# A change to a kernel

A Trainium2 kernel in raw Bass for eight cores. Each change is traced through the code before it is run; then its result is given, and at the end why.

## The inputs

From the reference program:

~~~python
D_MODEL = 1024
BATCH = 8
SEQ = 4096
DEPTH = 1
CHUNK = 64
N_META = 16
HG_DK = 128
HG_DV = 128
HG_HEADS = D_MODEL // HG_DK
HG_WIDTH = HG_HEADS * HG_DK
SUB = 16
POOL_WINDOWS = (2, 4, 8, 16)
POOL_GROUPS = 4
POOL_WIDTH = D_MODEL // 2
POOL_GC = POOL_WIDTH // POOL_GROUPS
D_FF = -(-8 * D_MODEL // (3 * 256)) * 256
EPS = 1e-6
IN_COLS = 4 * HG_WIDTH + POOL_WIDTH + 2 * D_MODEL
SPLIT_IDX = (HG_WIDTH, 2 * HG_WIDTH, 3 * HG_WIDTH, 4 * HG_WIDTH,
             4 * HG_WIDTH + POOL_WIDTH, 4 * HG_WIDTH + POOL_WIDTH + D_MODEL)
kernel_name = "hgrn2_pool_gated_hybrid_block"
def setup_inputs(seed: int = 0) -> dict:
    key = jax.random.key(seed)
    ks = jax.random.split(key, 16)
    f32 = jnp.float32
    def w(k, shape, fan_in):
        return jax.random.normal(k, shape, f32) * (fan_in ** -0.5)
    def gain(k, shape):
        return 1.0 + 0.05 * jax.random.normal(k, shape, f32)
    return {
        "x": jax.random.normal(ks[0], (BATCH, SEQ, D_MODEL), f32),
        "meta_tokens": jax.random.normal(ks[1], (N_META, D_MODEL), f32),
        "lb_logits": 0.1 * jax.random.normal(ks[2], (DEPTH + 1, HG_WIDTH), f32),
        "norm_mix_g": gain(ks[3], (DEPTH, D_MODEL)),
        "w_in": w(ks[4], (DEPTH, D_MODEL, IN_COLS), D_MODEL),
        "hg_norm_g": gain(ks[5], (DEPTH, HG_WIDTH)),
        "w_pool_grp": w(ks[6], (DEPTH, POOL_GROUPS, POOL_GC, POOL_GC), POOL_GC),
        "pool_scale": 1.0 + 0.1 * jax.random.normal(ks[7], (DEPTH, POOL_WIDTH), f32),
        "w_br_hgrn": w(ks[8], (DEPTH, HG_WIDTH, D_MODEL), HG_WIDTH),
        "w_br_pool": w(ks[9], (DEPTH, POOL_WIDTH, D_MODEL), POOL_WIDTH),
        "w_out": w(ks[10], (DEPTH, D_MODEL, D_MODEL), D_MODEL),
        "norm_ffn_g": gain(ks[11], (DEPTH, D_MODEL)),
        "w_ffn_gate": w(ks[12], (DEPTH, D_MODEL, D_FF), D_MODEL),
        "w_ffn_up": w(ks[13], (DEPTH, D_MODEL, D_FF), D_MODEL),
        "w_ffn_down": w(ks[14], (DEPTH, D_FF, D_MODEL), D_FF),
        "final_norm_g": gain(ks[15], (D_MODEL,)),
    }
~~~

## The kernel

This version passes the check below. Parts that the changes do not touch are left out, as marked.

~~~python
import numpy as np
import concourse.bass as bass
import concourse.mybir as mybir
from concourse.bass_utils import run_bass_kernel_spmd
from contextlib import ExitStack
F32 = mybir.dt.float32
BF16 = mybir.dt.bfloat16
AF = mybir.ActivationFunctionType
ALU = mybir.AluOpType
D = 1024
SEQ = 4096
NMETA = 16
TT = SEQ + NMETA
NTF = 496
NTM = 452
SIZES = [NTF] + [NTM] * 8
NT = len(SIZES)
OFFS = [sum(SIZES[:i]) for i in range(NT)]
DFF = 2816
NFC = DFF // 128
EPS = 1e-6
UW = 1024
NEXTRA = 7
NSLOT = 14
NAHEAD = 6
NDENSE = 5
LAG = 8
LANDING = 10.0
POOL_FROM = 2
MARGIN = 0.8
LOAD_US = 2.3
NH = 3
C_MASK, C_WC = 0, 256
C_TOT = C_WC + 64
CB_TOT = 128
P_G1, P_G2, P_G3, P_GHG, P_PSC, P_L0, P_L1 = 0, 8, 16, 24, 32, 36, 44
P_TOT = 52
def wunits():
    u = []
    for hf in range(2):
        for i in range(4):
            u.append((f"WI{hf}{i}", "in", i * 256, 2048 + hf * 512, 2, 512))
    for g in range(4):
        u.append((f"WXP{g}", "in", 0, 4096 + g * 128, 8, 128))
    u.append(("WGRP", "grp", 0, 0, 4, 128))
    for h in range(8):
        u.append((f"WF{h}", "in", 0, 1024 + h * 128, 8, 128))
        u.append((f"WQ{h}", "in", 0, h * 128, 8, 128))
        u.append((f"WOG{h}", "in", 0, 3072 + h * 128, 8, 128))
    for j in range(8):
        u.append((f"WGB{j}", "in", 0, 5632 + j * 128, 8, 128))
        u.append((f"WBP{j}", "brp", 0, j * 128, 4, 128))
        u.append((f"WGA{j}", "in", 0, 4608 + j * 128, 8, 128))
        u.append((f"WBH{j}", "brh", 0, j * 128, 8, 128))
    for j in range(8):
        u.append((f"WO{j}", "out", 0, j * 128, 8, 128))
    for fc in range(NFC):
        u.append((f"WG{fc}", "fg", 0, fc * 128, 8, 128))
        u.append((f"WU{fc}", "fu", 0, fc * 128, 8, 128))
    for j in range(8):
        for i, nk in enumerate((8, 8, 6)):
            u.append((f"WD{j}{i}", "fd", i * 1024, j * 128, nk, 128))
    return u
WU = wunits()
NU = len(WU)
UIDX = {u[0]: i for i, u in enumerate(WU)}
UNITS = {"XP": "WXP{}", "F": "WF{}", "Q": "WQ{}", "OG": "WOG{}", "GB": "WGB{}", "BP": "WBP{}", "GA": "WGA{}",
         "BH": "WBH{}", "OP": "WO{}", "FG": "WG{}", "FU": "WU{}"}
DENSE = ("XP", "GP", "F", "Q", "OG", "V", "GB", "BP", "GA", "BH", "OP", "FG", "FU", "D")
NORM_MM = {("N1", 0), ("N1", 1), ("N1", 2), ("N2", 0), ("N2", 1), ("N3", 0)}
LAST = NT - 1
X1_AFTER, X2_AFTER = ("O", 0, 5), ("FU", 0, 15)
def units_of(kind, i):
    if kind == "V":
        return [f"WI{i}{k}" for k in range(4)]
    if kind == "GP":
        return ["WGRP"]
    if kind == "D":
        return [f"WD{i % 24 // 3}{i % 3}"]
    return [UNITS[kind].format(i)] if kind in UNITS else []
def norm_groups(kind, t):
    if kind == "N3" and t == LAST:
        return 16
    return 8 if (kind, t) in NORM_MM else 1
def norm_base(kind, t):
    return sum(norm_groups(kind, u) for u in range(t))
def split(kind, t):
    return (kind, t) in (("N1", 0), ("N2", 0), ("N3", LAST))
def down_order():
    return (0, 1, 3, 4, 2, 5) + tuple(range(6, 24))
def groups_in_banks(kind, t, i):
    return [(kind, t, 4 * i + k) for k in range(4)] if kind in ("V", "GP") else [(kind, t, i)]
READER = {"F": "th", "Q": "qs", "OG": "thg", "V": "vc", "XP": "xc", "GP": "yc", "GB": "tb", "BP": "mb", "GA": "ta", "BH": "ma",
          "OP": "res", "FG": "sl", "FU": "ac", "N1": "lN1", "N2": "lN2", "N3": "lN3"}
def reader(kind, t, i):
    return ("dd", t, i // 3) if kind == "D" else (READER[kind], t, 0 if kind[0] == "N" else i)
def pe_time(kind, t, i):
    n = SIZES[t]
    col = n / 2400.0 + 0.0025
    if kind == "V":
        return 32 * 0.216
    if kind in ("BP", "GP"):
        return 4 * col
    if kind == "D":
        return (8, 8, 6)[i % 3] * col * (0.5 if t == LAST else 1.0)
    if kind in ("KA", "O"):
        return 0.45
    if kind == "P":
        return 0.23
    if kind == "PN":
        return col
    if kind in ("N1", "N2", "N3"):
        return col * (1 if norm_groups(kind, t) > 1 else 2)
    return 8 * col
def back(kind, t, i, n, per=8):
    at = per * t + i - n
    return [(kind, at // per, at % per)] if at >= 0 else []
def all_of(kind, t, n=8):
    return [(kind, t, k) for k in range(n)]
def planned(kind, t, i):
    if kind == "th":
# ... lines 122 to 142 left out
    if kind == "xc":
        return "a", 0.55, 3.0, "", [("XP", t, i)] + ([("pl", t, i - 1), ("hl", t, i - 1)] if i else all_of("dp", t) if t else [])
    if kind == "yc":
        return "a", 0.65, 1.0, "", [("GP", t, 0)]
    if kind in ("tb", "ta"):
# ... lines 148 to 152 left out
    if kind in ("lN1", "lN2", "lN3"):
# ... lines 154 to 156 left out
    if kind in ("rN1", "rN2", "rN3"):
        return "a", 0.58, 1.0, "e", [("l" + kind[1:], t, i)]
    if kind in ("qN1", "qN2", "qN3"):
# ... lines 160 to 180 left out
        return "v", 0.7, 4.0, "", [("rs", t, i), ("osb", t, i)] + ([("BH", t - 1, 7)] if t else [])
    if kind == "mb":
        return "v", 0.63, 2.5, "", [("tb", t, i), ("BP", t, i)]
    if kind == "ma":
        return "v", 0.63, 2.5, "", [("ta", t, i), ("BH", t, i), ("mb", t, i)]
    if kind == "mx":
        return ("v", 0.65, 3.0, "", [("ma", t, i)]) if t < POOL_FROM else ("p", 1.15, 2.0, "", [("ma", t, i)])
    if kind == "res":
        return "v", 0.63, 2.5, "", [("OP", t, i)]
    if kind == "win":
        g = (0, 0, 1, 1, 1, 2, 2, 2, 2, 3, 3, 3, 3, 3)[i]
        k = i - (0, 2, 5, 9)[g]
        if k == 0:
            before = ([("hl", t - 1, g)] if t else []) + ([("pl", t, g - 1)] if g else all_of("dp", t) if t else [])
        else:
            before = [("win", t, i - 1), ("xc", t, g)]
        return "p" if t >= POOL_FROM else "v", (0.2 if k == 0 else 1.0 if t >= POOL_FROM else 0.6), 5.0, "", before
    if kind == "hl":
        return "p" if t >= POOL_FROM else "v", 0.2, 5.0, "", [("xc", t, i), ("win", t, (1, 4, 8, 13)[i])]
    if kind == "pl":
        return "v", 0.65 if t else 1.0, 4.0, "", [("win", t, (1, 4, 8, 13)[i]), ("xc", t, i)] + ([("BP", t - 1, 7)] if t else [])
    if kind == "u":
        return "v", 0.69, 6.0, "", [("rN1", t, 0)] + ([("GA", t - 1, 7)] if t else [])
    if kind == "u2":
        return "v", 0.69, 7.0, "", [("rN2", t, 0)] + ([("FU", t - 1, NFC - 1)] if t else [])
    if kind == "ac":
        if (t, i) == (0, 0):
            return "v", 0.63, 2.5, "", [("sl", 0, 0), ("FU", 0, 0), ("F", 1, 0), ("V", 1, 0), ("Q", 1, 0)]
        return "v", 0.63, 2.5, "", [("sl", t, i), ("FU", t, i)] + (all_of("D", t - 1, 24) if t and i == 0 else back("ac", t, i, 1, NFC))
    if kind == "dd":
        return "v", 0.62, 2.5, "", [("D", t, 3 * i + 2)]
    if kind == "fin":
        return "v", 0.69, 4.0 if t == LAST else 25.0, "", [("rN3", t, i // 8)]
    k = kind[1:]
    chunk = 4 * (i // 7) + (0, 1, 0, 2, 0, 3, 0)[i % 7]
    there = [("X", t, 0)] if k == "N1" else [("res", t, chunk)] if k == "N2" else [("dd", t, chunk)]
    return "p", 1.0 if i % 7 in (0, 1, 3, 5) else 1.15, 5.0, "", there + (back(kind, t, i, 1, 14) if i else [])
class Plan:
    LAT = 0.2
    def __init__(self):
        self.steps, self.start, self.done, self.now = [], {}, {}, 8.0
        self.missing, self.follow, self.info = {}, {}, {}
        self.ready = {"a": [], "v": [], "p": []}
        self.free = {"a": 0.0, "v": 0.0, "p": 0.0}
        self.table, self.hold = "t", False
        self.pending, self.summed, self.last_norm = [], [], []
        self.bank, self.before, self.held, self.at = {}, {}, {}, 0
        self.mm_left = sum(norm_groups(*x) for x in NORM_MM)
        self.units, self.landed = [], 0.0
    def expect(self, kind, t, i, more=()):
        key = (kind, t, i)
        eng, dur, slack, table, before = planned(kind, t, i)
        there = max([self.now] + [self.done.get(x, 0.0) for x in before])
        before = [x for x in list(before) + list(more) if x not in self.done]
        self.info[key] = (eng, dur, slack, table)
        self.missing[key] = [set(before), there]
        for x in before:
            self.follow.setdefault(x, []).append(key)
        if not before:
            self.ready[eng].append((there, key))
    def finish(self, key, end):
        self.done[key] = end
        own = self.info[key][0] if key in self.info else None
        for f in self.follow.pop(key, ()):
            m = self.missing[f]
            m[0].discard(key)
            m[1] = max(m[1], end + (0.05 if own == self.info[f][0] else self.LAT + 0.1))
            if not m[0]:
                self.ready[self.info[f][0]].append((m[1], f))
    def pick(self, eng, limit):
        now = self.free[eng]
        if not self.ready[eng]:
            return None
        now = max(now, min(r for r, _ in self.ready[eng]))
        while now <= limit:
            best = None
            for r, key in self.ready[eng]:
                if r <= now:
                    _, _, slack, table = self.info[key]
                    due, cost = r + slack, 0.0
                    if table and table != self.table and eng == "a":
                        if due - 1.5 + (2.5 if self.hold else 0.0) > now:
                            continue
                        cost = 1.3
                    if best is None or (due + cost, key) < best[0]:
                        best = ((due + cost, key), r, key, cost)
            if best:
                return now, best
            now = now + 0.1
        return None
    def run(self, limit):
        while True:
            first = None
            for eng in "avp":
                p = self.pick(eng, limit)
                if p and p[0] <= limit and (first is None or p[0] < first[0]):
                    first = (p[0], eng, p[1])
            if first is None:
                return
            now, eng, (_, r, key, cost) = first
            _, dur, _, table = self.info[key]
            self.ready[eng].remove((r, key))
            if eng == "a" and table:
                self.table = table
                self.hold = key[0] == "ln" or (self.hold and key[0] != "eb")
            self.start[key] = now
            self.free[eng] = now + dur + cost + 0.05
            self.finish(key, now + dur + cost)
    def inputs(self, kind, t, i, banks=True):
        if kind in ("XP", "F", "Q", "OG", "GB", "GA"):
            need = all_of("u", t)
        elif kind == "V":
            need = all_of("u", t)
        elif kind == "GP":
            need = all_of("pl", t, 4)
        elif kind == "KA":
            need = [("kb", t, i), ("qq", t, i)] + back("osb", t, i, 1)
        elif kind == "P":
            need = [("mk", t, i)] + [("vc", t, 4 * (i // 4) + k) for k in range(4)]
        elif kind == "O":
            need = [("ch", t, 5 * i + 3)]
        elif kind == "PN":
            need = [("sq", t, i)] + back("rl", t, i, 1)
        elif kind == "BP":
            need = all_of("yc", t, 4)
        elif kind == "BH":
            need = all_of("go", t)
        elif kind == "OP":
            need = all_of("mx", t)
        elif kind in ("FG", "FU"):
            need = all_of("u2", t)
        elif kind == "D":
            need = all_of("ac", t, (8, 16, NFC)[i % 3])
        elif norm_groups(kind, t) > 1:
            need = [("q" + kind, t, i)]
        else:
            need = [("s" + kind, t, 13)]
        need = list(need)
        if not banks:
            return need
        if kind in DENSE and not (kind == "D" and i % 3):
            n = 4 if self.mm_left else NDENSE
            for k in range(len(groups_in_banks(kind, t, i))):
                b = self.held.get((self.at + k) % n)
                if b:
                    need.append(reader(*b))
        elif (kind, t) in NORM_MM and i == 0 and 4 in self.held:
            need.append(reader(*self.held[4]))
        elif kind == "PN" or (kind[0] == "N" and (kind, t) not in NORM_MM and i % 8 == 0):
            if self.held.get(5):
                need.append(self.held[5])
        return need
    def when(self, step, margin, banks=True):
        need = self.inputs(*step, banks)
        if any(x not in self.done for x in need):
            return None
        return max([self.done[x] for x in need] + [0.0]) + self.LAT + (margin if need else 0.0)
    def ready_by_now(self, step, margin):
        self.run(self.now)
        w = self.when(step, margin, step[0] not in DENSE)
        return w is not None and w <= self.now
    def place(self, kind, t, i, margin=0.0):
        step = (kind, t, i)
        limit = self.now
        self.run(limit)
        while self.when(step, margin) is None:
            limit += 0.5
            assert limit < self.now + 200, (step, [x for x in self.inputs(*step) if x not in self.done])
            self.run(limit)
        begin = max(self.now, self.when(step, margin))
        for u in units_of(kind, i) if t == 0 else ():
            n = len(self.units)
            self.landed = max(self.landed + LOAD_US, self.units[n - NSLOT - NEXTRA] + 4.0 if n >= NSLOT + NEXTRA else 14.0)
            begin = max(begin, self.landed)
            self.units.append(None)
        self.now = end = begin + pe_time(kind, t, i)
        self.units = [end if x is None else x for x in self.units]
        self.start[step] = begin
        self.steps.append(step)
        self.claim(kind, t, i)
        self.finish(step, end)
        if step == X1_AFTER:
            self.finish(("X", 1, 0), end + 36.0)
        elif step == X2_AFTER:
            self.finish(("X", 2, 0), end + 40.0)
    def claim(self, kind, t, i):
        if kind in DENSE:
            n = 4 if self.mm_left else NDENSE
            if kind == "D" and i % 3:
                self.bank[kind, t, i] = self.bank[kind, t, i - i % 3]
                return
            for key in groups_in_banks(kind, t, i):
                b = self.at % n
                self.at = b + 1
                self.bank[key], self.before[key], self.held[b] = b, self.held.get(b), key
        elif kind == "PN":
            self.held[5] = ("rl", t, i)
        elif kind in ("N1", "N2", "N3"):
            if (kind, t) in NORM_MM:
                self.mm_left -= 1
                if i == 0:
                    self.before[kind, t, 0] = self.held.get(4)
                self.held[4] = (kind, t, 0)
            else:
                self.held[5] = ("l" + kind, t, i // 8)
    def norms_due(self):
        for t in range(NH, NT):
            if ("X", t, 0) not in self.done and ("fin", t - NH, 7) in self.done:
                self.finish(("X", t, 0), self.done["fin", t - NH, 7] + 32.0)
        while self.pending and self.ready_by_now(self.pending[0], MARGIN):
            self.place(*self.pending.pop(0))
    def put(self, kind, t, i):
        self.norms_due()
        self.place(kind, t, i)
    def norm(self, kind, t):
        groups = norm_groups(kind, t)
        if groups == 1:
            for k in range(14):
                self.expect("s" + kind, t, k, self.summed if k == 0 else self.last_norm if k in (6, 13) else ())
            self.summed = [("s" + kind, t, 13)]
# ... lines 401 to 409 left out
    def flush(self, kind, t):
        while any(x[:2] == (kind, t) for x in self.pending):
            self.place(*self.pending.pop(0))
# ... lines 413 to 426 left out
    def feed_forward(self, t):
        for k in range(8):
            self.expect("u2", t, k)
        for k in range(NFC):
            self.expect("sl", t, k)
            self.expect("ac", t, k)
        for k in range(16 if t == LAST else 8):
            self.expect("dd", t, k)
            self.expect("fin", t, k)
def merge(p, t):
    for j in range(8):
        for kind in ("GB", "BP", "GA", "BH"):
            p.put(kind, t, j)
def make_plan():
# ... lines 441 to 447 left out
    p.flush("N1", 0)
    for k, i in (("XP", 0), ("F", 0), ("V", 0), ("XP", 1), ("Q", 0), ("OG", 0), ("XP", 2), ("KA", 0), ("V", 1), ("XP", 3), ("P", 0), ("F", 1), ("GP", 0),
                 ("Q", 1), ("OG", 1), ("O", 0), ("F", 2), ("PN", 0), ("KA", 1), ("Q", 2), ("P", 1), ("OG", 2)):
        p.put(k, 0, i)
# ... lines 452 to 470 left out
    for m in range(1, NT + 1):
# ... lines 472 to 486 left out
        def fill(k):
            for _ in range(k):
                if not work:
                    return
                if work[0] == ("FG", m - 1, 0):
                    p.flush("N2", m - 1)
                p.put(*work.pop(0))
        def chain(kind, i, least=0, keep=0):
            fill(least)
            while work and not p.ready_by_now((kind, m, i), MARGIN) and work[0] != ("FG", m - 1, 0):
                fill(1)
            while len(work) > keep and not p.ready_by_now((kind, m, i), MARGIN) and (work[0] != ("FG", m - 1, 0) or p.ready_by_now(work[0], MARGIN)):
                fill(1)
            p.put(kind, m, i)
        if m < NT:
# ... lines 502 to 521 left out
            for g in range(4):
                chain("XP", g, (0, 2, 2, 3)[g])
            fill(max(len(work) - 9, 0))
            chain("GP", 0, 0, 3)
            fill(len(work))
            if m >= 2:
                p.flush("N3", m - 2)
# ... lines 529 to 531 left out
        else:
            fill(len(work))
            p.flush("N3", m - 2)
    p.norm("N3", LAST)
# ... lines 536 to 538 left out
    p.flush("N3", LAST)
    p.run(p.now + 50.0)
    return p
PLAN = make_plan()
STEPS, END, BEGIN, BANK, BEFORE = PLAN.steps, PLAN.done, PLAN.start, PLAN.bank, PLAN.before
NORMS = []
# ... lines 545 to 547 left out
AHEAD = (("F", 1, 0), ("V", 1, 0), ("Q", 1, 0))
def unit_slots():
    order, slot, before, held = [], {}, {}, {}
    ring, extra, ahead = 0, 0, 0
    for kind, t, i in STEPS:
# ... lines 553 to 569 left out
UORDER, SLOT, USED_BEFORE = unit_slots()
LOADS = {}
# ... lines 572 to 575 left out
def by_time(items):
    return [x[1] for x in sorted(items, key=lambda x: x[0])]
def norm_end(kind, t, half=0):
    return END[kind, t, norm_groups(kind, t) - 1 if t < LAST or kind != "N3" else 8 * half + 7]
def planned_on(eng):
    return [(BEGIN[key], key) for key, info in PLAN.info.items() if info[0] == eng]
def act_order():
    o = planned_on("a")
    for k in range(4):
        o.append((k * 0.01, ("x0", 0, 2 * k + 1)))
    o.append((norm_end("N1", 0) + 2.0, ("lb", 0, 0)))
    o.append((norm_end("N1", 0) + 2.5, ("lnc", 0, 0)))
    for k in range(2):
        o.append((END["fin", LAST, 8 * k + 7] + 0.5, ("st", LAST, k)))
    return by_time(o)
def dve_order():
    o = planned_on("v")
    for i in range(3):
        o.append((norm_end("N1", 0) + 1.9 + 0.01 * i, ("ident", 0, i)))
    for i in range(5):
        o.append(((norm_end("N1", 0) + 1.95 if i < 2 else norm_end("N1", 0) + 2.3) + 0.01 * i, ("const", 0, i)))
    o.append((0.0, ("ones", 0, 0)))
    return by_time(o)
FIRST = [key for key, _ in UORDER if key[1] == 0]
def first_issues():
    out = []
    for n, key in enumerate(FIRST):
        prev = USED_BEFORE[key]
        at = END[prev[:3]] + 3.0 if prev else 0.2 * n
        out.append(max(at, out[-1] + 0.01) if out else 0.0)
    return out
ISSUE = first_issues()
def pool_order():
    o = planned_on("p") + [(0.1, ("clear", 0, 0))]
    for n in range(len(FIRST)):
        o.append((ISSUE[n], ("load", 0, n)))
    return by_time(o)
def sp_order():
    o = []
    def at(time, *step):
        o.append((time, step))
# ... lines 617 to 620 left out
    for n, key in enumerate(FIRST):
        when = ISSUE[n + LAG] if n + LAG < len(FIRST) else 1e9
        if key[0] in ("FG", "FU", "D"):
            when = min(when, ISSUE[n] + LANDING)
# ... lines 625 to 640 left out
    def __init__(self, t, off, n, bf16=False):
        self.t, self.off, self.n, self.half = t, off, n, bf16
    def ap(self, a=0, b=None, p=128):
        b = self.n if b is None else b
        assert 0 <= a < b <= self.n, (a, b, self.n)
        if self.half:
            return self.t[0:p, self.off + a // 2:self.off + b // 2].bitcast(BF16)
        return self.t[0:p, self.off + a:self.off + b]
    def sub(self, a, n):
        assert a + n <= self.n
        return Buf(self.t, self.off + a, n)
class Arena:
    def __init__(self, t, size):
        self.t, self.size, self.pos = t, size, 0
    def alloc(self, n):
        at = self.pos
        self.pos += n + (n % 2)
        assert self.pos <= self.size, (self.pos, self.size)
        return Buf(self.t, at, n)
def build_nc():
    nc = bass.Bass("TRN2", target_bir_lowering=False)
    def din(name, shape):
        return nc.dram_tensor(name, list(shape), F32, kind="ExternalInput").ap()
# ... lines 664 to 668 left out
    wsc = nc.dram_tensor("wsc", [NU, 128, UW], BF16, kind="Internal").ap()
    outT = nc.dram_tensor("outT", [D, SEQ], F32, kind="ExternalOutput").ap()
    FSZ = 26008
    BSZ = 39696
    with ExitStack() as es:
        fa_t = es.enter_context(nc.sbuf_tensor("fa", [128, FSZ], F32))
        ba_t = es.enter_context(nc.sbuf_tensor("ba", [128, BSZ], BF16))
        wr_t = es.enter_context(nc.sbuf_tensor("wr", [128, NSLOT * UW], BF16))
        psa = es.enter_context(nc.psum_tensor("psa", [128, 4096], F32))
        ps = [psa[:, i * 512:(i + 1) * 512] for i in range(8)]
        def sem(name):
            return es.enter_context(nc.semaphore("s_" + name))
# ... lines 681 to 705 left out
        FA, BA = Arena(fa_t, FSZ), Arena(ba_t, BSZ)
        KA_, P_, O_, PN_, NB_ = 6, 7, 6, 5, 4
        HBLK = [FA.alloc(8 * (NTM if i else NTF)) for i in range(NH)]
        H = [[b.sub(k * (b.n // 8), b.n // 8) for k in range(8)] for b in HBLK]
        QW = 256 + 3 * (NTF // 4)
        CF = FA.alloc(C_TOT)
        PRM = FA.alloc(P_TOT)
        LBV = FA.alloc(8 * 4)
        GHH = FA.alloc(8)
        PSCW = FA.alloc(4)
        LNC = FA.alloc(8)
        HS = []
        for i in range(3):
            blk = FA.alloc(4 * NTF)
            HS.append(dict(blk=blk, qs=blk.sub(0, NTF), th=blk.sub(NTF, NTF), en=blk.sub(2 * NTF, NTF), eb=blk.sub(3 * NTF, NTF),
                           QI=BA.alloc(QW), Kb=BA.alloc(NTF)))
        KA = [BA.alloc(4 * 256) for _ in range(2)]
        CLEARS = len(set(SIZES)) * 5 + 3 + 24 + 1
        GTA = [HS[2]["qs"], HS[2]["th"]]
        GTB = [HS[2]["en"], HS[2]["eb"]]
        THG = [FA.alloc(NTF) for _ in range(3)]
        XPW = 16 + NTF
        OSB = [FA.alloc(NTF) for _ in range(2)]
        RS = [FA.alloc(NTF) for _ in range(2)]
        XP, SA, SB = (HS[2]["blk"].sub(i * XPW, XPW) for i in range(3))
        SG = [FA.alloc(NTF) for _ in range(2)]
        RSTD = [FA.alloc(NTF) for _ in range(3)]
        HALO = FA.alloc(64)
        TST = [FA.alloc(128) for _ in range(8)]
        TCH = FA.alloc(3 * 128)
        DPREV = [FA.alloc(1) for _ in range(8)]
        U = [BA.alloc(NTF) for _ in range(8)]
        U2 = [BA.alloc(NTF) for _ in range(8)]
        ACT = [BA.alloc(NTF) for _ in range(NFC)]
        V = BA.alloc(4 * 1024)
        MIX = [Buf(fa_t, HS[0]["blk"].off + j * NTF // 2, NTF, True) for j in range(8)]
        GO = [BA.alloc(NTF) for _ in range(8)]
        YP = [BA.alloc(NTF) for _ in range(4)]
        S123 = [BA.alloc(3 * 128) for _ in range(2)]
        SQ = [BA.alloc(NTF) for _ in range(4)]
        SQA, SQB = FA.alloc(NTF), FA.alloc(NTF)
        SBF = [[BA.alloc(128) for _ in range(8)] for _ in range(2)]
        ONESB = BA.alloc(128)
        RM = {n: (ACT[NFC - 1] if n == NTF and n not in SIZES[1:] else BA.alloc(n)) for n in sorted(set(SIZES))}
        WSLOT = [Buf(wr_t, i * UW, UW) for i in range(NSLOT)] + [Buf(fa_t, HBLK[2].off + i * UW // 2, UW, True) for i in range(NEXTRA)]
        WSLOT += [Buf(ba_t, ACT[0].off + i * UW, UW) for i in range(NAHEAD)]
        IDENT = HBLK[1].sub(0, CB_TOT)
        NRST = {"N1": RSTD[0], "N2": RSTD[1], "N3": RSTD[2]}
        def low(t):
            return NMETA if t == 0 else 0
        def head_set(h):
            return HS[(h + 1) % 3]
        def cols(kind, t, i):
            if t == LAST and kind in ("D", "N3"):
                n = SIZES[t] // 2
                return (n, 2 * n) if i >= (24 if kind == "D" else 8) else (0, n)
            return (low(t) if kind != "N1" else 0, SIZES[t])
        def unit_done(kind, t, i, k):
            if kind == "V":
                return v_mm, 14 * t + 7 * i + (k + 1 if k < 3 else 7)
            if kind == "D":
                return dn_mm, 24 * t + down_rank(t, i) + 1
            if kind in ("FG", "FU"):
                return {"FG": fg_mm, "FU": fu_mm}[kind], NFC * t + i + 1
            if kind == "GP":
                return gp_mm, 4 * t + 4
            if kind == "XP":
                return xp_mm, 4 * t + i + 1
            return {"F": f_mm, "Q": q_mm, "OG": og_mm, "GB": gb_mm, "BP": bp_mm, "GA": ga_mm, "BH": bh_mm, "OP": op_mm}[kind], 8 * t + i + 1
        def down_rank(t, i):
            return 24 * (i // 24) + down_order().index(i % 24)
        def evicted(kind, t, i):
            if kind in ("FG", "FU"):
                return {"FG": sl_ok, "FU": ac_ok}[kind], NFC * t + i + 1
            if kind in ("XP", "GP"):
                return {"XP": xc_ok, "GP": yc_ok}[kind], 4 * t + i + 1
            if kind == "D":
                return dd_ok, 8 * t + i // 3 + 1
            if kind in n_mm:
                return nl_ok[kind], t + 1
            return {"F": th_ok, "Q": qs_ok, "OG": thg_ok, "V": vc_ok, "GB": tb_ok, "BP": mb_ok, "GA": ta_ok, "BH": ma_ok, "OP": res_ok}[kind], 8 * t + i + 1
        def norm_before(kind, t, half=0):
            at = NORMS.index((kind, t, half))
            return NORMS[at - 1] if at else None
        def norm_done(kind, t, half):
            return norm_base(kind, t) + (norm_groups(kind, t) if (kind, t) != ("N3", LAST) else 8 * half + 8)
        def squares_before(kind, t, k, odd):
            n = 0
            for u in range(t + 1):
                g = norm_groups(kind, u)
                if g == 1:
                    continue
                last = g if u < t else k + 1
                n += sum(1 for x in range(last) if (x % 2 if split(kind, u) else 0) == odd)
            return n
        def sum_count(kind, t):
            return sum(1 for u in range(t + 1) if norm_groups(kind, u) == 1)
        def tensor_program(e):
            def unit(kind, t, i, k=0):
                key = (kind, t, i, k)
                if (kind, t, i) in AHEAD:
                    e.wait_ge(ahead_in, 16 * NAHEAD)
                    return WSLOT[SLOT[key]]
                e.wait_ge(w_in["v" if t == 0 else "w", SLOT[key]], 16 * LOADS[key])
                return WSLOT[SLOT[key]]
            def bank(kind, t, i):
                b = BEFORE[kind, t, i]
                if b:
                    e.wait_ge(*evicted(*b))
                return ps[BANK[kind, t, i]]
            def project(out, w, src, a, b, start=True, stop=True):
                last = None
                for k, s in enumerate(src):
                    last = e.matmul(out[:, 0:b - a], lhsT=w.ap(k * 128, (k + 1) * 128), rhs=s.ap(a, b), start=start and k == 0, stop=stop and k == len(src) - 1)
                return last
            for kind, t, i in STEPS:
                n, lo, c = SIZES[t], low(t), SIZES[t] // 4
                n8 = 8 * t + i + 1
                if kind in ("F", "Q", "OG", "XP"):
                    if (kind, i) == ("F" if t else "XP", 0):
                        e.wait_ge(u_ok, 8 * t + 8)
                    out = bank(kind, t, i)
                    done = {"F": f_mm, "Q": q_mm, "OG": og_mm, "XP": xp_mm}[kind]
                    project(out, unit(kind, t, i), U, 0, n).then_inc(done, 1)
                elif kind == "V":
                    for k in range(4):
                        w = unit(kind, t, i, k)
                        for ci in range(4):
                            if k == 0:
                                bank("V", t, 4 * i + ci)
                            out = ps[BANK["V", t, 4 * i + ci]]
                            e.matmul(out[0:c, 0:512], lhsT=U[2 * k].ap(ci * c, (ci + 1) * c), rhs=w.ap(0, 512), start=k == 0, stop=False)
                            mm = e.matmul(out[0:c, 0:512], lhsT=U[2 * k + 1].ap(ci * c, (ci + 1) * c), rhs=w.ap(512, 1024), start=False, stop=k == 3)
                            if k == 3 or ci == 3:
                                mm.then_inc(v_mm, 1)
                elif kind == "GP":
                    w = unit(kind, t, i)
                    e.wait_ge(pl_ok, 4 * t + 4)
                    for g in range(4):
                        out = bank("GP", t, g)
                        e.matmul(out[:, 0:n], lhsT=w.ap(g * 128, (g + 1) * 128), rhs=YP[g].ap(0, n), start=True, stop=True).then_inc(gp_mm, 1)
                elif kind == "KA":
                    s = head_set(i)
                    q = s["QI"]
                    e.wait_ge(kb_ok, n8)
                    e.wait_ge(qq_ok, n8)
                    if n8 > 1:
                        e.wait_ge(osb_ok, n8 - 1)
                    else:
                        e.wait_ge(ident_ok, 3)
                        e.wait_ge(clear_ok, CLEARS)
                    for k in range(4):
                        step = 128 + k * c
                        rhs = q.t[0:128, q.off:q.off + 2 * step].rearrange("p (k s) -> p k s", k=2)[:, :, 0:128] if k else q.ap(0, 256)
                        mm = e.matmul(ps[KA_ + k // 2][0:c, (k % 2) * 256:(k % 2) * 256 + 256], lhsT=s["Kb"].ap(k * c, (k + 1) * c), rhs=rhs, start=True, stop=True)
                    mm.then_inc(ka_mm, 1)
                elif kind == "P":
                    ka = KA[i % 2]
                    e.wait_ge(mk_ok, n8)
                    if i % 4 == 0:
                        e.wait_ge(vc_ok, 8 * t + 4 * (i // 4) + 4)
                    for k in range(4):
                        vo = k * 1024 + i * 128
                        mm = e.matmul(ps[P_][:, k * 128:(k + 1) * 128], lhsT=ka.ap(k * 256, k * 256 + 128, p=c), rhs=V.ap(vo, vo + 128, p=c), start=True, stop=True)
                    mm.then_inc(p_mm, 1)
                elif kind == "O":
                    ka, st, qi = KA[i % 2], S123[i % 2], head_set(i)["QI"]
                    e.wait_ge(ch_ok, 5 * (n8 - 1) + 4)
                    for k in range(4):
                        vo = k * 1024 + i * 128
                        out = ps[O_][:, k * c:(k + 1) * c]
                        e.matmul(out, lhsT=V.ap(vo, vo + 128, p=c), rhs=ka.ap(k * 256 + 128, k * 256 + 128 + c, p=c), start=True, stop=False)
                        before = SBF[t % 2][i].ap() if k == 0 else st.ap((k - 1) * 128, k * 128)
                        mm = e.matmul(out, lhsT=before, rhs=qi.ap(128 + k * c, 128 + (k + 1) * c), start=False, stop=True)
                    mm.then_inc(o_mm, 1)
                elif kind == "PN":
                    e.wait_ge(sq_ok, n8)
                    if n8 > 1:
                        e.wait_ge(rl_ok, n8 - 1)
                    b = last_norm_in_bank5(t, i)
                    if b:
                        e.wait_ge(nl_ok[b[0]], b[1] + 1 + b[2])
                    e.matmul(ps[PN_][:, 0:n], lhsT=ONESB.ap(), rhs=SQ[2 + i % 2].ap(0, n), start=True, stop=True).then_inc(pn_mm, 1)
                elif kind in ("GB", "GA"):
                    out = bank(kind, t, i)
                    project(out, unit(kind, t, i), U, lo, n).then_inc({"GB": gb_mm, "GA": ga_mm}[kind], 1)
                elif kind == "BP":
                    if i == 0:
                        e.wait_ge(yc_ok, 4 * t + 4)
                    out = bank(kind, t, i)
                    project(out, unit(kind, t, i), YP, lo, n).then_inc(bp_mm, 1)
                elif kind == "BH":
                    if i == 0:
                        e.wait_ge(go_ok, 8 * t + 8)
                    out = bank(kind, t, i)
                    project(out, unit(kind, t, i), GO, lo, n).then_inc(bh_mm, 1)
                elif kind == "OP":
                    if i == 0:
                        e.wait_ge(mx_ok, 8 * t + 8)
                    out = bank(kind, t, i)
                    project(out, unit(kind, t, i), MIX, lo, n).then_inc(op_mm, 1)
                elif kind in ("FG", "FU"):
                    if (kind, i) == ("FG", 0):
                        e.wait_ge(u2_ok, 8 * t + 8)
                    out = bank(kind, t, i)
                    project(out, unit(kind, t, i), U2, lo, n).then_inc({"FG": fg_mm, "FU": fu_mm}[kind], 1)
                elif kind == "D":
                    a, b = cols(kind, t, i)
                    r = i % 3
                    k0, nk = 8 * r, (8, 8, 6)[r]
                    out = bank(kind, t, i) if r == 0 else ps[BANK[kind, t, i]]
                    if i < 3:
                        e.wait_ge(ac_ok, NFC * t + k0 + nk)
                    project(out, unit(kind, t, i), ACT[k0:k0 + nk], a, b, start=r == 0, stop=r == 2).then_inc(dn_mm, 1)
                elif (kind, t) in NORM_MM or (kind, t) == ("N3", LAST):
                    a, b = cols(kind, t, i)
                    half, k = i // 8, i % 8
                    out = ps[PN_ if t == LAST else NB_]
                    if i == 0 and BEFORE.get((kind, t, 0)):
                        e.wait_ge(*evicted(*BEFORE[kind, t, 0]))
                    if t == LAST and k == 0:
                        e.wait_ge(nl_ok["N3"], t + half)
                        e.wait_ge(nl_ok["N2"], t + 1)
                        e.wait_ge(rl_ok, 8 * t + 8)
                    if split(kind, t) and i % 2:
                        e.wait_ge(dq_ok[kind], squares_before(kind, t, i, 1))
                    else:
                        e.wait_ge(aq_ok[kind], squares_before(kind, t, i, 0))
                    if (kind, t, i) == ("N1", 0, 0):
                        e.wait_ge(const_ok, 1)
                    e.matmul(out[:, 0:b - a], lhsT=ONESB.ap(), rhs=square_buffer(kind, t, k).ap(0, b - a), start=k == 0, stop=k == 7).then_inc(n_mm[kind], 1)
                else:
                    e.wait_ge(ps_ok[kind], 14 * sum_count(kind, t))
# ... lines 939 to 941 left out
                    elif b:
                        e.wait_ge(nl_ok[b[0]], b[1] + 1)
                    e.matmul(ps[PN_][:, 0:n], lhsT=ONESB.ap(), rhs=SQ[0].ap(0, n), start=True, stop=False)
                    e.matmul(ps[PN_][:, 0:n], lhsT=ONESB.ap(), rhs=SQ[1].ap(0, n), start=False, stop=True).then_inc(n_mm[kind], 1)
        bank5 = [x for x in STEPS if x[0] == "PN" or (x[0] in n_mm and x[:2] not in NORM_MM and x[:2] != ("N3", LAST))]
        def last_in_bank5(kind, t):
            at = bank5.index((kind, t, 0))
            return bank5[at - 1] if at else None
        def last_norm_in_bank5(t, h):
            at = bank5.index(("PN", t, h))
            return bank5[at - 1] if at and bank5[at - 1][0] != "PN" else None
        def square_buffer(kind, t, k):
            return SQ[k % 4] if (kind, t) == ("N1", 0) else SQ[k % 2]
        def square_free(kind, t, i):
            back = 4 if (kind, t) == ("N1", 0) else 2
            half, k = i // 8, i % 8
            if k >= back:
                return n_mm[kind], norm_base(kind, t) + i - back + 1
            b = norm_before(kind, t, half)
            return (n_mm[b[0]], norm_done(*b)) if b else None
        def set_free(e, t, h):
            if h >= 3:
                e.wait_ge(dp_ok, 8 * t + h - 2)
            elif h == 0 and t:
                e.wait_ge(dp_ok, 8 * t - 1)
            elif h == 1 and t:
                e.wait_ge(mx_ok, 8 * t)
            elif h == 1:
                e.wait_ge(pl_ok, 4)
                e.wait_ge(hl_ok, 4)
            elif h == 2 and t:
                e.wait_ge(op_mm, 8 * t)
        def scalar_program(e):
            for kind, t, i in act_order():
# ... lines 976 to 978 left out
                if kind == "th":
                    set_free(e, t, i)
                    e.wait_ge(f_mm, n8)
                    e.activation(out=s["th"].ap(0, n), in_=ps[BANK["F", t, i]][:, 0:n], func=AF.Tanh, scale=0.5).then_inc(th_ok, 1)
                elif kind == "qs":
                    e.wait_ge(q_mm, n8)
                    e.activation(out=s["qs"].ap(0, n), in_=ps[BANK["Q", t, i]][:, 0:n], func=AF.Silu).then_inc(qs_ok, 1)
                elif kind == "thg":
                    if n8 > 3:
                        e.wait_ge(osb_ok, n8 - 3)
                    e.wait_ge(og_mm, n8)
                    e.activation(out=THG[i % 3].ap(0, n), in_=ps[BANK["OG", t, i]][:, 0:n], func=AF.Tanh, scale=0.5).then_inc(thg_ok, 1)
                elif kind == "ln":
                    e.wait_ge(th_ok, n8)
# ... lines 993 to 999 left out
                elif kind == "sq":
                    e.wait_ge(o_mm, n8)
                    if n8 > 2:
                        e.wait_ge(pn_mm, n8 - 2)
                    e.activation(out=SQ[2 + i % 2].ap(0, n), in_=ps[O_][:, 0:n], func=AF.Square).then_inc(sq_ok, 1)
                elif kind == "rl":
                    e.wait_ge(pn_mm, n8)
                    if n8 > 2:
                        e.wait_ge(go_ok, n8 - 2)
                    e.activation(out=RS[i % 2].ap(0, n), in_=ps[PN_][:, 0:n], func=AF.Ln, scale=1.0 / 128, bias=EPS).then_inc(rl_ok, 1)
                elif kind == "rs":
                    e.wait_ge(rl_ok, n8)
                    e.activation(out=RS[i % 2].ap(0, n), in_=RS[i % 2].ap(0, n), func=AF.Exp, scale=-0.5).then_inc(rs_ok, 1)
                elif kind == "vc":
                    vo = (i % 4) * 1024 + (i // 4) * 512
                    e.wait_ge(v_mm, 14 * t + 7 * (i // 4) + 4 + i % 4)
                    if t and i == 0:
                        e.wait_ge(o_mm, 8 * t)
                    e.activation(out=V.ap(vo, vo + 512, p=c), in_=ps[BANK["V", t, i]][0:c, 0:512], func=AF.Copy).then_inc(vc_ok, 1)
                elif kind == "xc":
                    e.wait_ge(xp_mm, 4 * t + i + 1)
# ... lines 1021 to 1023 left out
                    elif t:
                        e.wait_ge(dp_ok, 8 * t + 8)
                    e.activation(out=XP.ap(16, 16 + n), in_=ps[BANK["XP", t, i]][:, 0:n], func=AF.Copy).then_inc(xc_ok, 1)
                elif kind == "yc":
                    e.wait_ge(gp_mm, 4 * t + i + 1)
                    e.activation(out=YP[i].ap(0, n), in_=ps[BANK["GP", t, i]][:, 0:n], func=AF.Identity, scale=PSCW.ap(i, i + 1)).then_inc(yc_ok, 1)
                elif kind in ("tb", "ta"):
                    gate, mm, stage, done = (GTB, gb_mm, "GB", tb_ok) if kind == "tb" else (GTA, ga_mm, "GA", ta_ok)
                    if kind == "tb" and i >= 2:
                        e.wait_ge(mx_ok, n8 - 2)
# ... lines 1034 to 1037 left out
                    e.wait_ge(mm, n8)
                    e.activation(out=gate[i % 2].ap(lo, n), in_=ps[BANK[stage, t, i]][:, 0:n - lo], func=AF.Tanh, scale=0.5).then_inc(done, 1)
                elif kind == "sl":
                    if t or i >= 2:
                        e.wait_ge(ac_ok, NFC * t + i - 1)
                    e.wait_ge(fg_mm, NFC * t + i + 1)
                    e.activation(out=SG[i % 2].ap(lo, n), in_=ps[BANK["FG", t, i]][:, 0:n - lo], func=AF.Silu).then_inc(sl_ok, 1)
                elif kind[0] == "l" and kind[1:] in n_mm:
                    k = kind[1:]
                    a, b = cols(k, t, 8 * i)
                    e.wait_ge(n_mm[k], norm_done(k, t, i))
                    if t and i == 0:
                        e.wait_ge({"N1": u_ok, "N2": u2_ok, "N3": fin_ok}[k], 8 * t)
                    b5 = ps[NB_ if (k, t) in NORM_MM else PN_]
                    e.activation(out=norm_rows(k, i).ap(0, b - a), in_=b5[:, 0:b - a], func=AF.Ln, scale=1.0 / D, bias=EPS).then_inc(nl_ok[k], 1)
                elif kind[0] == "r" and kind[1:] in n_mm:
# ... lines 1054 to 1084 left out
        def norm_rows(k, half):
            return RSTD[0] if half else NRST[k]
        def store_of(t, k0, k1, a, b):
            blk = HBLK[t % NH]
            src = blk.ap().rearrange("p (kc n) -> p kc n", kc=8)[:, k0:k1, a:b]
            dst = outT[k0 * 128:k1 * 128, OFFS[t] + a - NMETA:OFFS[t] + b - NMETA].rearrange("(kc p) n -> p kc n", p=128)
            return dst, src
        def times_two(e, t, h, n):
            s = head_set(h)
            e.wait_ge(qs_ok, 8 * t + h + 1)
            e.wait_ge(eb_ok, 8 * t + h + 1)
            e.tensor_tensor(out=s["QI"].ap(128, 128 + n), in0=s["qs"].ap(0, n), in1=s["eb"].ap(0, n), op=ALU.mult).then_inc(qq_ok, 1)
        def window(e, t, i):
# ... lines 1098 to 1100 left out
            if k == 0:
# ... lines 1102 to 1107 left out
                else:
                    e.wait_ge(clear_ok, CLEARS)
                e.tensor_copy(out=XP.ap(0, 16), in_=HALO.ap(g * 16, (g + 1) * 16)).then_inc(win_ok, 1)
                return
            src = (XP, SA, SB, SA)[k - 1]
            dst = (SA, SB, SA, SB)[k - 1]
            sh = 1 << (k - 1)
# ... lines 1115 to 1119 left out
        def halo_out(e, t, g):
            n = SIZES[t]
            e.wait_ge(xc_ok, 4 * t + g + 1)
            e.wait_ge(win_ok, 14 * t + (1, 3, 6, 10)[g])
            e.tensor_copy(out=HALO.ap(g * 16, (g + 1) * 16), in_=XP.ap(n, n + 16)).then_inc(hl_ok, 1)
        def mix(e, t, j, n, lo):
            e.wait_ge(ma_ok, 8 * t + j + 1)
            e.tensor_tensor(out=MIX[j].ap(lo, n), in0=GTA[j % 2].ap(lo, n), in1=GTB[j % 2].ap(lo, n), op=ALU.add).then_inc(mx_ok, 1)
        def vector_program(e):
            for kind, t, i in dve_order():
# ... lines 1130 to 1149 left out
                elif kind == "ch":
# ... lines 1151 to 1163 left out
                    dec = s["eb"].sub(q * c - 1, 1) if q else DPREV[h]
                    e.scalar_tensor_tensor(out=chain[q + 1].ap(), in0=chain[q].ap(), scalar=dec.ap(), in1=ps[P_][:, q * 128:(q + 1) * 128],
                                           op0=ALU.mult, op1=ALU.add).then_inc(ch_ok, 1)
                elif kind == "osb":
                    e.wait_ge(thg_ok, n8)
                    e.wait_ge(sq_ok, n8)
                    e.scalar_tensor_tensor(out=OSB[i % 2].ap(0, n), in0=THG[i % 3].ap(0, n), scalar=1.0, in1=ps[O_][:, 0:n], op0=ALU.add, op1=ALU.mult).then_inc(osb_ok, 1)
                elif kind == "so":
                    e.wait_ge(ch_ok, 5 * n8)
# ... lines 1173 to 1181 left out
                elif kind in ("mb", "ma"):
                    gate, ready, mm, stage, done = (GTB, tb_ok, bp_mm, "BP", mb_ok) if kind == "mb" else (GTA, ta_ok, bh_mm, "BH", ma_ok)
                    g = gate[i % 2]
                    e.wait_ge(ready, n8)
                    e.wait_ge(mm, n8)
                    e.scalar_tensor_tensor(out=g.ap(lo, n), in0=g.ap(lo, n), scalar=1.0, in1=ps[BANK[stage, t, i]][:, 0:n - lo], op0=ALU.add, op1=ALU.mult).then_inc(done, 1)
                elif kind == "mx":
                    mix(e, t, i, n, lo)
                elif kind == "res":
                    h = H[t % NH][i]
                    e.wait_ge(op_mm, n8)
                    e.scalar_tensor_tensor(out=h.ap(lo, n), in0=ps[BANK["OP", t, i]][:, 0:n - lo], scalar=0.5, in1=h.ap(lo, n), op0=ALU.mult, op1=ALU.add).then_inc(res_ok, 1)
                elif kind == "win":
                    window(e, t, i)
                elif kind == "hl":
                    halo_out(e, t, i)
                elif kind == "pl":
# ... lines 1199 to 1202 left out
                    if t and i == 0:
                        e.wait_ge(bp_mm, 8 * t)
                    pooled = e.scalar_tensor_tensor(out=YP[i].ap(0, n), in0=XP.ap(16, end), scalar=-float(w), in1=sw.ap(16, end), op0=ALU.mult, op1=ALU.add)
                    if t:
                        pooled.then_inc(pl_ok, 1)
# ... lines 1208 to 1210 left out
                    e.wait_ge(const_ok, 9 + 2 * i + 2)
                    e.scalar_tensor_tensor(out=YP[i].ap(0, 16), in0=XP.ap(16, 32), scalar=-float(w), in1=SQA.ap(0, 16), op0=ALU.mult, op1=ALU.add).then_inc(pl_ok, 1)
                elif kind == "u":
                    if i == 0:
# ... lines 1215 to 1228 left out
                elif kind == "ac":
# ... lines 1230 to 1233 left out
                    elif i == 0:
                        e.wait_ge(f_mm, 8 + 1)
                        e.wait_ge(v_mm, 14 + 7)
                        e.wait_ge(q_mm, 8 + 1)
                    e.tensor_tensor(out=ACT[i].ap(lo, n), in0=ps[BANK["FU", t, i]][:, 0:n - lo], in1=SG[i % 2].ap(lo, n), op=ALU.mult).then_inc(ac_ok, 1)
                elif kind == "dd":
                    a, b = cols("D", t, 3 * i)
                    h = H[t % NH][i % 8]
                    e.wait_ge(dn_mm, 24 * t + down_rank(t, 3 * i + 2) + 1)
                    e.tensor_tensor(out=h.ap(a, b), in0=ps[BANK["D", t, 3 * i]][:, 0:b - a], in1=h.ap(a, b), op=ALU.add).then_inc(dd_ok, 1)
                elif kind == "fin":
                    a, b = cols("N3", t, i)
# ... lines 1246 to 1265 left out
                elif kind == "ones":
                    e.memset(ONESB.ap(), 1.0).then_inc(const_ok, 1)
                elif kind == "ident":
                    e.wait_ge(cst_in[2], 16)
# ... lines 1270 to 1285 left out
        def pool_program(e):
            names, summed = dict(UORDER), None
            for kind, t, i in pool_order():
# ... lines 1289 to 1301 left out
                elif kind == "clear":
# ... lines 1303 to 1311 left out
                    e.memset(HALO.ap(), 0.0).then_inc(clear_ok, 1)
                    e.wait_ge(clear_ok, len(widths))
                    for m in widths:
                        for k in range(4):
# ... lines 1316 to 1410 left out
            def _(e):
                tensor_program(e)
            @block.scalar
            def _(e):
                scalar_program(e)
            @block.vector
            def _(e):
                vector_program(e)
            @block.gpsimd
            def _(e):
                pool_program(e)
            @block.sync
            def _(e):
                sync_program(e)
    return nc
def make_consts():
    cf = np.zeros((128, C_TOT), np.float32)
    cfb = np.zeros((128, CB_TOT), np.float32)
    cfb[:, 0:128] = np.eye(128, dtype=np.float32)
    s = np.arange(128)[:, None]
    t = np.arange(128)[None, :]
    cf[:, C_MASK:C_MASK + 128] = 1.0
    cf[:, C_MASK + 128:C_MASK + 256] = (s <= t).astype(np.float32)
    for g in range(4):
        w = 2 << g
        cf[:, C_WC + g * 16:C_WC + (g + 1) * 16] = (w / np.minimum(np.arange(16) + 1, w)).astype(np.float32)[None, :]
    return cf, cfb
def fm(v, n):
    return np.ascontiguousarray(np.asarray(v, np.float32).reshape(n, 128).T)
_NC_CACHE = {}
# ... lines 1441 to 1476 left out
~~~

## The check

Each version is built for the chip and then run in the instruction-level simulator with its race detector on. The run must end, and the outputs must be finite and agree with the reference within bounds. A version can fail by a data race, a semaphore race, a deadlock, NaN or inf, wrong values, a read of memory that it has not written, or a refusal by the build. The simulator fills memory that was never written with NaN and refuses most reads of bytes that still belong to an earlier tile. The race detector takes semaphore waits and drains, with what follows from them, as order. Queue order serves between TensorE's matmuls and transposes, except in the row-tile case below; on another engine it does not order a compute instruction's write after an earlier compute instruction's read, whatever the distance. It also counts as data races, when nothing orders them, two engines on one PSUM bank and 32-partition quadrant, reads included; two matmuls from different row tiles of one tiling mode into one bank and quadrant; and two Pool instructions in which different Q7 cores both read or both write the same 16 partitions, the cores being counted from each operand's start partition. A wait on an engine's compute instruction covers its earlier compute instructions. Most reads of SBUF or PSUM bytes last written under another tensor's name are refused, padding included.

## Change 1, to the kernel above

~~~diff
--- before.py
+++ after.py
@@ -69,6 +69,7 @@
 DENSE = ("XP", "GP", "F", "Q", "OG", "V", "GB", "BP", "GA", "BH", "OP", "FG", "FU", "D")
 NORM_MM = {("N1", 0), ("N1", 1), ("N1", 2), ("N2", 0), ("N2", 1), ("N3", 0)}
 LAST = NT - 1
+MM_SINGLES = 8 * len(NORM_MM)
 X1_AFTER, X2_AFTER = ("O", 0, 5), ("FU", 0, 15)
 def units_of(kind, i):
     if kind == "V":
@@ -227,6 +228,7 @@
         self.bank, self.before, self.held, self.at = {}, {}, {}, 0
         self.mm_left = sum(norm_groups(*x) for x in NORM_MM)
         self.units, self.landed = [], 0.0
+        self.warm = 0
     def expect(self, kind, t, i, more=()):
         key = (kind, t, i)
         eng, dur, slack, table, before = planned(kind, t, i)
@@ -348,6 +350,13 @@
             assert limit < self.now + 200, (step, [x for x in self.inputs(*step) if x not in self.done])
             self.run(limit)
         begin = max(self.now, self.when(step, margin))
+        if t == 0 and ("u", 0, 7) in self.done and self.mm_left == MM_SINGLES - 8 and begin - self.now > 0.6:
+            for k in range(int((begin - self.now) / 0.42)):
+                self.steps.append(("W", 0, self.warm))
+                self.start["W", 0, self.warm] = self.now
+                self.now += 0.21
+                self.done["W", 0, self.warm] = self.now
+                self.warm += 1
         for u in units_of(kind, i) if t == 0 else ():
             n = len(self.units)
             self.landed = max(self.landed + LOAD_US, self.units[n - NSLOT - NEXTRA] + 4.0 if n >= NSLOT + NEXTRA else 14.0)
@@ -886,6 +895,8 @@
                     if b:
                         e.wait_ge(nl_ok[b[0]], b[1] + 1 + b[2])
                     e.matmul(ps[PN_][:, 0:n], lhsT=ONESB.ap(), rhs=SQ[2 + i % 2].ap(0, n), start=True, stop=True).then_inc(pn_mm, 1)
+                elif kind == "W":
+                    e.matmul(ps[NB_][:, 0:n], lhsT=ONESB.ap(), rhs=U[0].ap(0, n), start=True, stop=True)
                 elif kind in ("GB", "GA"):
                     out = bank(kind, t, i)
                     project(out, unit(kind, t, i), U, lo, n).then_inc({"GB": gb_mm, "GA": ga_mm}[kind], 1)
~~~

### Trace

1. Hunks, in order.
 - `MM_SINGLES = 8 * len(NORM_MM)` adds a constant, 8 × 6 = 48.
 - `self.warm = 0` adds a counter to `Plan`.
 - `place` may put steps `("W", 0, k)` in front of the step being placed, each advancing `now` by 0.21.
 - `tensor_program` emits, per W, one matmul into `ps[NB_]` (bank 4, columns 0:496) from `ONESB` and `U[0]`, with no wait and no increment.

2. When can the guard hold? `mm_left` starts as the sum of `norm_groups` over `NORM_MM`, 6 × 8 = 48. `claim` takes one off for each such group. The guard needs 48 - 8 = 40, so norm N1 of tile 0 is complete and no other bank-4 norm has begun. `p.flush("N1", 0)` stands just before the first `p.put`, that of `("XP", 0, 0)`. Lines 441 to 447 are left out, but nothing printed places another norm before XP 0.

3. Does `("u", 0, 7) in self.done` mean that u has finished by `self.now`? For XP 0, `inputs` returns `all_of("u", t)`. The loop `while self.when(step, margin) is None` raises `limit` and runs the other engines' models until all eight u have an entry. `done` then holds end times beyond `self.now`, because `now` does not move in that loop. The test is therefore true although u lies in the planned future.

4. Size of the gap at XP 0. After the last N1 matmul come lN1, rN1 (0.58, perhaps 1.3 for a table) and eight u of 0.69 + 0.05 each, about 5.9 for u alone. `begin - self.now` is then above 6, past the limit of 0.6. `int(6 / 0.42)` is 14, so at least about 14 W are appended to `steps` ahead of `("XP", 0, 0)`. They take about 3 units from `now`, still before the planned end of u.

5. What does the queue execute? The order is N1 groups 0 to 7, then W 0 to 13 or more, then XP 0. The only u wait is in the F/Q/OG/XP branch: `if (kind, i) == ("F" if t else "XP", 0): e.wait_ge(u_ok, 8 * t + 8)`. It is issued after the W. The last wait before W 0 is for the squares of N1, which sit in `SQ`, not in `U`. So W reads `U[0].ap(0, 496)` while VectorE's u has yet to write it, and nothing printed orders the two.

6. Could u be ordered after W by some other road? u follows rN1 and lN1, and lN1 waits `n_mm[k]` at `norm_done`, 8 for tile 0. The eighth increment comes from the N1 matmul, which precedes W. A wait on it covers earlier TensorE instructions only. W carries no `then_inc`, and u waits for nothing issued at or after W, so the read of `U[0]` against u's write of it is a data race.

7. Bank 4 is next. N1 of tile 0 accumulates in `ps[NB_]`, and ScalarE reads it with `in_=b5[:, 0:b - a]`, `b5 = ps[NB_ ...]`, after `n_mm` reaches 8. W 0 is queued directly behind that eighth matmul with `start=True` on the same columns, and no wait on `nl_ok["N1"]` stands before it. The PSUM page of the Trainium skill says a TensorE write and a ScalarE access to one bank and quadrant at once raise a collision. Here W can also overwrite the sum before Ln reads it. This is a second race, met at lN1.

8. Operand legality: `ONESB` is 128×128 bf16, `U[0]` 128×496 bf16, and the output is 496 fp32, or 1984 bytes of a 2048-byte bank. `ONESB` is written under `const_ok`, which N1 group 0 already waits on. That part holds.

9. Other users of `STEPS`: `bank5` keeps only PN and kinds in `n_mm`, so W is not in it. `units_of("W", 0)` gives an empty list. `unit_slots` is partly left out and cannot be followed fully.

10. Later W, after XP 0, would have u settled by `u_ok`, and lN1 through u's chain. They do not mend the first batch. Since `U[0]` has no earlier printed writer, the first W may also read NaN fill and put it into bank 4. That is a rival first symptom on the same instruction.

11. Weighing: two unordered pairs, W against lN1 on bank 4 and W against u on `U[0]`, follow from the printed waits on every schedule. The unwritten read comes from the same place and depends on how the simulator treats it. The forecast is a data race reported first, with a read of unwritten memory next in likelihood.

Verdict before the run: it fails with a data race (chance of passing: 4 in 100).

### Result

The version read memory that it had not written, or went out of bounds.

~~~text
RuntimeError: Attempt to read data for sbuf tensor ba (id: 7) accessed memory that's uninitialized
~~~

## Trying a fix

Steps 5 and 10: tensor `ba` holds `U[0]`, the moving operand of the first W. A repair must supply written data without consuming the gap: `ONESB`, already covered by `const_ok`. Step 7's bank 4 overlap with lN1 needs `nl_ok["N1"]`.

~~~diff
--- before.py
+++ after.py
@@ -897,5 +897,8 @@
                     e.matmul(ps[PN_][:, 0:n], lhsT=ONESB.ap(), rhs=SQ[2 + i % 2].ap(0, n), start=True, stop=True).then_inc(pn_mm, 1)
                 elif kind == "W":
-                    e.matmul(ps[NB_][:, 0:n], lhsT=ONESB.ap(), rhs=U[0].ap(0, n), start=True, stop=True)
+                    if i == 0:
+                        e.wait_ge(nl_ok["N1"], 1)
+                    for k in range(4):
+                        e.matmul(ps[NB_][:, k * 128:(k + 1) * 128], lhsT=ONESB.ap(), rhs=ONESB.ap(), start=True, stop=True)
                 elif kind in ("GB", "GA"):
                     out = bank(kind, t, i)
~~~

`ONESB` is written once, before N1 group 0, so W reads neither unwritten nor changing bytes. The wait puts every W after lN1 of tile 0, and lN1 needs only earlier N1 matmuls, so no cycle arises. Later norms enter bank 4 in queue order and their readers wait on `n_mm`. Four 128-column outputs fill exactly 512 fp32. The remaining risk is small: left-out users of `STEPS`, though the failing version already built with W steps in it. Chance of passing: 92 in 100.

The patched version passed the check.

The run confirms that W on `ONESB`, behind `nl_ok["N1"]`, passes; nothing was run on a chip. The operand change cures the unwritten read. No run tested the bank 4 wait alone, though the printed lines call for it. The patch gives up W's overlap with lN1, and the plan still starts W before lN1 ends. Keeping `U[0]` and waiting for `u_ok` before W was another place to mend, at the cost of the overlap with u.

## Why change 1 failed

The check decides the case: a version fails by reading memory that it has not written. Before the change, XP 0 was the first to read `U`, behind `e.wait_ge(u_ok, 8 * t + 8)`, and no matmul wrote bank 4 between norm N1 of tile 0 and lN1.

A chip could give wrong results (not run): W overwrites bank 4 while lN1 may be reading it.

The trace in hindsight. Steps 3 to 5 found the cause, and step 10 named the symptom. Step 11 went wrong: it said the unwritten read "depends on how the simulator treats it" and put the race first. The check states the treatment: a read of memory that the version has not written fails it.

The order was also printed. lN1 has `e.wait_ge(n_mm[k], norm_done(k, t, i))`, and u comes after lN1 and rN1, while W 0 has no wait of its own. Step 10 called the read a mere rival because it "may" meet NaN fill; the printed chain made it close to certain.

The races of steps 6 and 7 are real by the printed waits, but the message does not report them. In the patched version both close: W no longer reads `U[0]`, and it waits for lN1 before it writes bank 4.

To carry over. When a planner inserts unguarded instructions, check whether its "done" entry means finished by now or merely scheduled, and find the wait that precedes the insertion on that queue. If the operand's first write depends on a later step, rank the unwritten read ahead of the race on the same bytes.
